# A change to a kernel

A Trainium2 kernel in raw Bass. Each change is traced through the code before it is run; then its result is given, and at the end why.

## The inputs

From the reference program:

~~~python
D_MODEL = 1024
BATCH = 1
SEQ = 512
DEPTH = 1
GRID_W = 64
CTX_LEN = 256
CHUNK = 128
RET_HEADS = 4
RET_DK = 128
RET_DV = 128
ML_HEADS = 4
ML_DH = 128
RET_W = RET_HEADS * RET_DK
RET_VW = RET_HEADS * RET_DV
ML_W = ML_HEADS * ML_DH
N_ML_GATES = 4 * ML_HEADS
FFN_HIDDEN = -((-8 * D_MODEL) // (3 * 256)) * 256
ROPE_BASE = 10000.0
EPS = 1e-6
IN_WIDTHS = (RET_W, RET_W, RET_VW, RET_VW, ML_W, ML_W, ML_W, ML_W, N_ML_GATES, D_MODEL, D_MODEL)
IN_COLS = sum(IN_WIDTHS)
DEPTH_2 = 4
N_MIXERS = 3
N_A = (DEPTH_2 + 2) // 3
N_B = (DEPTH_2 + 1) // 3
N_C = DEPTH_2 // 3
NORM_EPS = 1e-6
Q_BLOCK = 128
NEG_INF = -1e30
MOD_GAIN = 0.5
A_HEADS = 8
A_Q_RANK = 512
A_KV_RANK = 256
A_NOPE = 128
A_ROPE = 64
A_VDIM = 128
A_WIDTH = A_HEADS * A_VDIM
A_IN = A_Q_RANK + A_KV_RANK + A_ROPE + A_WIDTH
B_HEADS = 16
B_KV_HEADS = 4
B_GROUP = B_HEADS // B_KV_HEADS
B_HDIM = 64
B_WINDOW = 128
B_BLOCK = 128
B_WIDTH = B_HEADS * B_HDIM
B_KVW = B_KV_HEADS * B_HDIM
C_WIDTH = D_MODEL
def setup_inputs(seed=0):
    out = dict(first_inputs(seed))
    for name, value in second_inputs(seed + 1).items():
        if name != "x":
            out[name + "_2"] = value
    return out
def setup_inputs(seed=0):
    import zlib
    import numpy as np
    out = dict(_drawn_inputs(seed))
    spreads = {}
    factors = {'norm1_gain': 5.105,
     'norm2_gain': 8.0,
     'g_pre_2': 7.23,
     'g_post_2': 8.0,
     'a_g_q_2': 8.0,
     'a_g_kv_2': 8.0,
     'b_sink_2': 8.0,
     'c_conv_b_2': 5.258,
     'c_f_freq_2': 8.0}
    for name, (base, spread) in spreads.items():
        noise = np.random.default_rng([zlib.crc32(name.encode()), seed]).standard_normal(out[name].shape)
        drawn = base * np.exp(spread * noise) if base else spread * noise
        out[name] = __import__('jax').numpy.asarray(drawn.astype(out[name].dtype))
    for name, factor in factors.items():
        out[name] = (out[name] * factor).astype(out[name].dtype)
    return out
~~~

## The kernel

This version passes the check below. Parts that the changes do not touch are left out, as marked.

~~~python
import math
from collections import deque
from contextlib import ExitStack
import numpy as np
import concourse.bass as bass
from concourse import mybir
F32 = mybir.dt.float32
F32R = mybir.dt.float32r
ALU = mybir.AluOpType
ACT = mybir.ActivationFunctionType
AX = mybir.AxisListType
P = 128
D = 1024
KD = 8
NC_, NX = 256, 512
T = NC_ + NX
SEGS = ((0, NC_), (NC_, T))
CSEG, XSEG = SEGS[:1], SEGS[1:]
# ... lines 19 to 32 left out
        self.sem, self.n, self.at, self.counted = sem, 0, {}, False
    def up(self, *names, by=1):
        if not self.counted:
            self.n += by
            for x in names:
                self.at[x] = self.n
                if isinstance(x, Place):
                    x.by = self
        return self.sem, by
    def of(self, name):
        return self.sem, self.at[name] if self.counted else self.at.get(name, 0)
class Place:
    def __init__(self, i, prev):
        self.i, self.prev, self.by = i, prev, None
class Ring:
    def __init__(self, n):
        self.free = deque((i, None) for i in range(n))
    def take(self):
        return Place(*self.free.popleft())
    def claim(self, i):
        x = next(x for x in self.free if x[0] == i)
        self.free.remove(x)
        return Place(*x)
    def drop(self, *places):
        for x in places:
            self.free.append((x.i, x))
class Gate:
    def __init__(self, engine):
        self.engine, self.top = engine, {}
    def wait_ge(self, sem, n):
        if n > self.top.get(sem.name, 0):
            self.top[sem.name] = n
            if self.engine is not None:
                self.engine.wait_ge(sem, n)
# ... lines 67 to 73 left out
    def __init__(self, nk, rhs, src, groups, off, tok=0):
        self.nk, self.rhs, self.src, self.groups, self.off, self.tok = nk, rhs, src, groups, off, tok
        self.banks, self.blocks, self.warm = [], {}, []
def build_program(nc, I, O):
    ctx = ExitStack()
    made = [0]
    def sb(shape, dt=F32, name="t", stack=None):
# ... lines 81 to 84 left out
    pe = Signal(sem("pe_stage_done"))
    act = Signal(sem("act_stage_done"))
    dve = Signal(sem("dve_stage_done"))
# ... lines 88 to 91 left out
    def dmas(name, n=1):
        x = [Signal(sem(f"{name}{i}")) for i in range(n)]
        landed.extend(x)
        return x
    def emptied(place):
        return place.prev.by.of(place.prev) if place.prev and place.prev.by else (pe.sem, 0)
    NR, NS, AHEAD, NM, NT, NE = 3, 3, 2, 2, 6, 6
# ... lines 99 to 113 left out
    MODX = sb([P, 144], name="modx")
    MODC = sb([P, 144], name="modc")
    COEF = sb([P, 160], name="coef")
    TMP = sb([P, NT, T], name="tmp")
# ... lines 118 to 120 left out
    ps = ctx.enter_context(nc.psum_tensor("ps", [P, 8, 512], F32))
    psf = ps[:, :, :].rearrange("p a b -> p (a b)")
    xpark = nc.dram_tensor("xpark", (P, KD, T), F32, kind="Internal").ap()
    upark = nc.dram_tensor("upark", (24, P, T), F32, kind="Internal").ap()
    wall = I["wall"]
    s0 = ExitStack()
    EARLY = sb([P, NE, SLOT], name="early", stack=s0)
# ... lines 128 to 133 left out
    HH = sb([P, KD, T], F32R, "hh", sH)
    HL = sb([P, KD, T], F32R, "hl", sH)
    H = (HH, HL)
# ... lines 137 to 145 left out
    CS = sb([P, 2, NX], name="cs", stack=s2)
# ... lines 147 to 163 left out
    CS2 = sb([P, 2, NX], name="cs2", stack=sX)
# ... lines 165 to 181 left out
    Q2 = sb([P, 2, 2, T], F32R, "q2", sS)
    KG = [sb([P, 2, T], F32R, "kg", sS) for _ in range(2)]
# ... lines 184 to 213 left out
    s_raw, s_mod, s_early = dmas("raw", NR), dmas("mod", NM), dmas("early", NE)
    s_cc, s_cols, s_cb, s_cs, s_mask, s_wd = (dmas(x)[0] for x in ("cc", "cols", "cb", "cs", "mask", "wd"))
    s_x, s_tmp, s_ptmp = dmas("x", KD), dmas("tmp", NT), dmas("ptmp", NT)
    s_ctx, s_cs2, s_out, s_fw = (dmas(x)[0] for x in ("ctx", "cs2", "out", "fw"))
    s_park = dict(zip((0, NC_), dmas("park", 2)))
    s_up, s_u = dmas("upark", NT), dmas("u", 6)
    s_w3, s_del, s_tab, s_tc = dmas("w3", 2), dmas("del", 2), dmas("tab", 4), dmas("times")[0]
    order = []
    banks, tmps = Ring(8), Ring(NT)
    mring, smr = Ring(NM), Ring(4)
    def stage(kind, *args):
        order.append((kind, args))
    def latent_tiles(base):
# ... lines 227 to 244 left out
        tile.blocks[k] = (m, (wt["at"] % 8) * P)
# ... lines 246 to 274 left out
    last_tile, up_slot, cq_free = {}, {}, {}
# ... lines 276 to 282 left out
        while key not in summed:
# ... lines 284 to 310 left out
    def spread(main, extra):
        n, at = len(main), 0
        for i, f in enumerate(main):
            f()
            to = (i + 1) * len(extra) // n
# ... lines 316 to 322 stand in the diff
        def step(k):
            if k == 0:
                g.banks = [banks.claim(i) for i in at] or [banks.take() for _ in range(tok // 2 if tok else len(groups))]
            block(g, k, 2 if tok else 1)
            stage("tokens" if tok else "product", g, k)
            if k == nk - 1:
                pump(pumps)
                evac(g)
        return [lambda k=k: step(k) for k in range(nk)]
    def wide_stages(n, nk, rhs, src, groups, evac, off=0, warm=()):
# ... lines 333 to 345 left out
    class Two:
# ... lines 347 to 362 left out
        def context(self, i, k):
            g = self.ctx_tiles[i]
            if k == 0:
                g.banks = [banks.take()]
            m, c = g.blocks[k] = self.main_tiles[i].blocks[k]
            wt["cap"] = wt["limit"]
            wt["end"][m] = (g, k)
            stage("product", g, k)
            if c == SLOT - P:
                give(m)
    def play(stages):
        for f in stages:
            f()
    def chunks_of(a, b):
        return [(c0, min(b, c0 + 512)) for c0 in range(a, b, 512)]
    def rms_stages(rid, X, src, a, b, width, nk):
        cs = chunks_of(a, b)
        bk = [banks.take() for _ in cs]
# ... lines 381 to 385 left out
        R = tmps.take()
# ... lines 387 to 420 left out
    tH = norm_stages(0, [[(s_x[k], "x")] for k in range(KD)], SEGS, (COEF[:, 8:16], COEF[:, 0:8]),
# ... lines 422 to 428 left out
    def v_stages(ph, pair):
# ... lines 430 to 438 left out
        return tile_stages(KD, H, tH, None, evac, tok=6, warm=first)
    def rope_stages(g, i, cs, cs_mark, scale, swap, hi, lo, name, free, later):
        b = g.banks[i]
        a_, c_ = g.groups[i]
# ... lines 443 to 454 stand in the diff
        stage("rope_plain", g, b, ps[:, b.i, :], scale, j, m, dst, name, place)
        banks.drop(b)
        tmps.drop(j, m)
    def kq_stages(ph, h, rot):
# ... lines 459 to 509 left out
        rs, bk = {}, {}
# ... lines 511 to 571 left out
        bk = [banks.take() for _ in range(2)]
# ... lines 573 to 703 left out
        play(tile_stages(KD, H, mH, XSEG, ev_out(c), off=NC_, warm=() if c else [(None, 9)]))
# ... lines 705 to 708 left out
    R = rms_stages(1, F, x1, NC_, T, D, KD)
    tH = norm_stages(1, x1, XSEG, (COEF[:, 0:8],), (MODX[:, 24:32],), (dve, "coef2"), NC_, R, (act, ("rstd", 1)), (pe, last_tile["x1"]))
# ... lines 711 to 767 left out
                last_tile["ffn", half] = g
# ... lines 769 to 780 left out
    def first_in(evac):
        sums, t = entry["sums"], entry["last"]
        bk = [[banks.take()] for _ in range(2)]
        stage("gain_sum", bk[0][0], sums[0], t)
        R = tmps.take()
# ... lines 786 to 789 left out
        sx, sc, both = normed(0)
# ... lines 791 to 811 left out
        for n, (i, k) in enumerate(first.steps):
            first.context(i, k)
            if n % KD == KD - 1:
                ahead(min(wt["at"] // 8 + AHEAD, wt["limit"]))
# ... lines 816 to 833 stand in the diff
        stage("out_take", l, k, a, b, g, j, att_end)
# ... lines 835 to 853 left out
        src = out_begin(l, tO, att_end, XSEG)
# ... lines 855 to 858 left out
        bk, R = [banks.take()], tmps.take()
# ... lines 860 to 868 left out
    def cross(before, l, first, leave, n):
        tO, att_end = before
        q = l - 1
        c0, c = 48 + 24 * l, 32 + 32 * l
        need(f"sh{l}")
        need(f"sc{l}")
        src = out_begin(q, tO, att_end, SEGS)
# ... lines 876 to 893 left out
        R = tmps.take()
        def rest(i):
            for k in range(KD):
                last.context(i, k)
# ... lines 898 to 943 left out
        at = {0: (COEF[:, c + 8:c + 16], MODC[:, c0:c0 + 8], (pe, last.ctx_tiles[5])), NC_: (COEF[:, c:c + 8], MODX[:, c0:c0 + 8], (pe, last.main_tiles[5]))}
# ... lines 945 to 989 left out
    def silu_evac(l, c):
        def evac(g):
            t = [tmps.take() for _ in g.groups]
            stage("silu", l, c, g, t)
            banks.drop(*g.banks)
            tmps.drop(*t)
# ... lines 996 to 1015 stand in the diff
            t = tmps.take()
            stage("exp", u, s, u["bk"][s], u["sm"], t)
            banks.drop(*u["bk"][s])
            u["t"].append(t)
# ... lines 1020 to 1032 left out
        def multiply(self):
# ... lines 1034 to 1042 left out
            self.ptr.drop(p)
            if 2 * c + n == len(u["keys"]) and u["done"]:
                stage("take", u)
                banks.drop(u["box"]["b"])
# ... lines 1047 to 1054 stand in the diff
            self.multiply()
            if n:
# ... lines 1057 to 1066 left out
            for f in rests:
                f()
# ... lines 1069 to 1090 stand in the diff
        def cq(c):
            def evac(g):
# ... lines 1093 to 1095 left out
        tH, done = enter(gr, cq)
# ... lines 1097 to 1102 left out
        def latent_norm(base, nk, segs, width, gain, squares):
            a, b = segs[0][0], segs[-1][1]
            rid, cs = ("lat", l, base), chunks_of(a, b)
# ... lines 1106 to 1109 left out
            R = tmps.take()
# ... lines 1111 to 1124 left out
        play(tile_stages(KD, H, tH, gr, cq(3)))
        squares = latent_squares(0, 4, gr)
# ... lines 1127 to 1134 stand in the diff
        box = {}
        def gate(c):
# ... lines 1137 to 1150 left out
        free = [(dve, ("half", l, 6)), *att_free, *[(pe, ("w", m)) for m in slot_of if slot_of[m][0] >= NS]]
        ptr = Ring(4)
        att = Attend(ptr)
# ... lines 1154 to 1220 left out
    def two_in(before, l, evac):
        sx, sc, tH = normed(l)
# ... lines 1223 to 1235 left out
        tail_weights[l] = [(pe, ("w", m)) for m in slot_of if slot_of[m][0] >= NS]
        wt["six"] = 0
# ... lines 1238 to 1245 stand in the diff
        kb, qb = Ring(2), Ring(2)
        b2 = {}
        def make_v():
            def evac(g):
# ... lines 1250 to 1256 stand in the diff
                b2["kg", n] = p
                dst = [KG[x][:, p.i, :] for x in range(2)]
                for i, (a, b) in enumerate(g.groups):
                    if a == NC_:
                        rope_stages(g, i, CS2, (s_cs2, "cs2"), None, SW32, dst[0][:, a:b], dst[1][:, a:b], ("kg", l, n), (p, free), att.later)
                    else:
                        stage("split", g, g.banks[i], ps[:, g.banks[i].i, 0:b - a], dst[0][:, a:b], dst[1][:, a:b], None, ("kgc", l, n), p, free)
                        banks.drop(g.banks[i])
            play(tile_stages(KD, H, tH, SEGS, evac, at=att.spare()[0:2]))
        def make_q(n):
# ... lines 1267 to 1274 stand in the diff
            for q0 in (2, 4, 0):
                bx = {}
                for i in range(2):
# ... lines 1278 to 1280 left out
                    keys = [0, 1] + ([] if qt < 2 else list(range(2 + b0, 3 + b1)))
# ... lines 1282 to 1294 stand in the diff
                kb.drop(k)
# ... lines 1296 to 1313 left out
    def table(name, seg, g, k, c0, c1):
        n = SEG[seg][1]
        h = n // 2
        nk, width, base = (h // P, n, 0) if name == "fwd" else (n // P, h, 2 * (h // P) * n)
        at = base + (g * nk + k) * width
        return TAB[seg][:, at + c0:at + c1]
    def hyena(l, before, att_free):
        plain.update(i for i, x in enumerate(tiles) if isinstance(x, tuple) and x[0] in ("long", "short"))
# ... lines 1322 to 1352 left out
        tH = two_in(before, l, conv)
# ... lines 1354 to 1358 left out
        for base in range(6, 24, 6):
# ... lines 1360 to 1509 left out
    start_free = [(dve, ("ffn", 1, 7)), (pe, last_tile["ffn", 1])]
# ... lines 1511 to 1514 left out
    before = mla(0, 0, enter_0, True, start_free)
    before = swa(1, before, tail(0))
    before = hyena(2, before, tail(1))
# ... lines 1518 to 1521 left out
    before = mla(3, 1, enter_3, False, tail(2))
# ... lines 1523 to 1527 left out
    def wait_all(w, *marks):
        for m in marks:
            if m is None:
                continue
            if isinstance(m, Place):
                w.wait_ge(*emptied(m))
            elif isinstance(m, tuple) and isinstance(m[0], Signal):
                w.wait_ge(*m[0].of(m[1]))
            else:
                wait_all(w, *m)
# ... lines 1538 to 1541 left out
    def tensor_program(e, w):
# ... lines 1543 to 1546 left out
        def warm(place, *paced):
            w.wait_ge(*act.of("zeror"))
            w.wait_ge(*emptied(place))
            for mark, n in paced:
                wait_all(w, mark)
                for _ in range(n):
                    e.matmul(ps[:, place.i, :], zeror[:, :], onesr[:, 0:1].broadcast_to([P, 512]), start=True, stop=True)
# ... lines 1554 to 1594 left out
        def done(x, g, k, last):
            names = [("w", m) for m in ends.get((g, k), [])] + ([g] if last else [])
            if names:
                x.then_inc(*pe.up(*names))
        def product(g, k):
# ... lines 1600 to 1603 left out
            for (a, b), p in zip(g.groups, g.banks):
                if k == 0:
                    w.wait_ge(*emptied(p))
                R = (g.rhs[0][:, k, a - g.off:b - g.off], g.rhs[1][:, k, a - g.off:b - g.off])
                x = mm3(ps[:, p.i, 0:b - a], L, R, k == 0, k == g.nk - 1)
            done(x, g, k, k == g.nk - 1)
        def tokens(g, k):
# ... lines 1611 to 1613 left out
            R = weights_at(g, k, 2)
# ... lines 1615 to 1690 left out
        def score(u, s, bk, sm):
            l, h = u["l"], u["h"]
            wait_all(w, bk)
            base = bk[0].i * 512
            if u["kind"] == "mla":
# ... lines 1696 to 1707 left out
                for o, c0, c1 in parts:
                    mm3(o, (QN[i][0][:, q], QN[i][1][:, q]), (KN[0][:, i, c0:c1], KN[1][:, i, c0:c1]), True, False)
                    e.matmul(o, u["qr"][:, q], KR[0][:, c0:c1], start=False, stop=False)
                for o, c0, c1 in parts:
# ... lines 1712 to 1732 stand in the diff
                    x = e.matmul(o2, q, k[1][:, c0:c1], start=False, stop=True)
            x.then_inc(*pe.up(("score", l, h, u["qt"], s), *(u["free"] if s else [])))
        def turn(u, c, n, b, p):
            w.wait_ge(*emptied(b))
            last = 2 * c + n == len(u["keys"])
            for q in range(n):
                for s in range(2):
                    w.wait_ge(*dve.of(("prob", u["l"], u["h"], u["qt"], s)))
                    o = (2 * q + s) * P
                    x = e.transpose(ps[:, b.i, o:o + P], TMP[:, u["t"][s].i, (2 * c + q) * P:(2 * c + q + 1) * P], ident[:, :])
            x.then_inc(*pe.up(("turn", u["l"], u["h"], u["qt"], c), *(u["t"] if last else [])))
# ... lines 1744 to 1823 left out
        do = {"shift": shift, "zeros": zeros, "sum_squares": sum_squares, "gain_sum": gain_sum, "plain_sum": plain_sum, "product": product, "tokens": tokens, "r_score": r_score, "r_value": r_value,
              "head_sq": head_sq, "ml_cols": ml_cols, "ml_max": ml_max, "m_score": m_score, "m_value": m_value, "m_den": m_den, "m_out": m_out,
              "out_sum": out_sum, "score": score, "turn": turn, "value": value, "net_in": net_in, "net_2": net_2, "filter": filter_,
              "tab": tab, "z_turn": z_turn, "forward": forward, "inverse": inverse}
# ... lines 1828 to 1830 left out
    def scalar_program(e, w):
        A = e.activation
# ... lines 1833 to 1868 left out
        def weights(m):
# ... lines 1870 to 1876 left out
        def coef1():
            w.wait_ge(*s_cols.of("cols"))
            A(LGT, col("decay", 0, 8), ACT.Abs).then_inc(*act.up("lg0"))
# ... lines 1880 to 1886 left out
        def split(g, b, src, hi, lo, scale, name, place, extra=None):
            wait_all(w, (pe, g), place, extra)
            A(hi, src, ACT.Copy, scale=1.0 if scale is None else scale).then_inc(*act.up(name))
# ... lines 1890 to 1898 stand in the diff
        def evict(g, b, src, dst, scale, name, place):
            wait_all(w, (pe, g), place)
            A(dst, src, ACT.Copy, scale=scale).then_inc(*act.up(name, b))
        def rope_plain(g, b, src, scale, j, m, dst, name, place):
# ... lines 1903 to 1905 left out
            x.then_inc(*act.up(("rot", name)))
        def decay(h):
# ... lines 1908 to 1957 left out
        def m_score(h, t, d, kb, qb, b, m, span):
            c0, c1, dg = span
            tm = TMP[:, m.i, 0:NX]
# ... lines 1961 to 1990 left out
        def merge_split(c, g):
            wait_all(w, (dve, ("merge", c)), (pe, g))
            A(HH[:, c, 0:NX], F[:, c, 0:NX], ACT.Copy, scale=0.5).then_inc(*act.up(("Hm", c)))
# ... lines 1994 to 1996 left out
        def ffn_split(half, jj, t):
            w.wait_ge(*dve.of(("fu", half, jj)))
            if jj == 0:
# ... lines 2000 to 2006 stand in the diff
            A(MSK2[:, :], TMP[:, t.i, 0:384], ACT.Copy).then_inc(*act.up("setup2", t))
        def cq(l, c, g, free):
            wait_all(w, (pe, g), free)
            for i, ((a, b), p) in enumerate(zip(g.groups, g.banks)):
                A(CQ[:, c, a:b], ps[:, p.i, 0:b - a], ACT.Copy).then_inc(*act.up(("cq", l, c, a), p))
# ... lines 2012 to 2037 left out
        def turn(u, c, n, b, p):
            wait_all(w, (pe, ("turn", u["l"], u["h"], u["qt"], c)), p, u["ptfree"])
            A(PT[:, p.i, 0:256 * n], ps[:, b.i, 0:256 * n], ACT.Copy).then_inc(*act.up(("pt", u["l"], u["h"], u["qt"], c), b))
        def stack(g, b, src, m, dst, name, free):
            wait_all(w, (pe, g) if g else (dve, ("roped", name)), free)
            for s in range(2):
                x = A(dst[0:64, s, :], src[64 * s:64 * s + 64, :], ACT.Copy)
            x.then_inc(*act.up(name))
# ... lines 2046 to 2109 left out
        do = {"begin": begin, "square": square, "rstd": rstd, "norm_a": norm_a, "weights": weights, "coef1": coef1, "cond2s": cond2s,
              "split": split, "rope": rope, "rope_split": rope_split, "evict": evict, "rope_plain": rope_plain, "decay": decay, "r_out": r_out,
              "head_sq": head_sq, "head_rstd": head_rstd, "ret_gate": ret_gate, "gates": gates, "ml_logf": ml_logf, "ml_cols": ml_cols, "ml_max": ml_max,
              "m_score": m_score, "m_den": m_den, "ml_gate": ml_gate, "y_split": y_split, "merge": merge,
              "merge_split": merge_split, "ffn_gate": ffn_gate, "ffn_split": ffn_split, "setup2": setup2, "cq": cq, "rope_raw": rope_raw,
              "raw_copy": raw_copy, "silu": silu, "half": half, "exp": exp, "turn": turn, "stack": stack, "v_twice": v_twice, "o_split": o_split, "out_take": out_take,
# ... lines 2116 to 2119 left out
    def vector_program(e, w):
        TT, TS, STT = e.tensor_tensor, e.tensor_scalar, e.scalar_tensor_tensor
# ... lines 2122 to 2166 left out
        def coef1():
# ... lines 2168 to 2186 left out
        def norm_b(gen, k, segs, B_, off, t, *last):
# ... lines 2188 to 2193 left out
        def weights_lo(m):
# ... lines 2195 to 2199 left out
        def split(g, b, src, hi, lo, scale, name, place, extra=None):
            w.wait_ge(*act.of(name))
            if scale is None:
                x = TT(lo, src, hi.bitcast(F32), ALU.subtract)
            else:
                x = STT(lo, src, scale, hi.bitcast(F32), ALU.mult, ALU.subtract)
            x.then_inc(*dve.up(name, b))
# ... lines 2207 to 2220 stand in the diff
        def rope_split(m, n, hi, lo, name, free):
            w.wait_ge(*act.of(name))
            TT(lo, TMP[:, m.i, 0:n], hi.bitcast(F32), ALU.subtract).then_inc(*dve.up(name, m))
        def rope_plain(g, b, src, scale, j, m, dst, name, place):
            rot, tm = TMP[:, j.i, 0:NX], TMP[:, m.i, 0:NX]
            wait_all(w, (act, ("rot", name)), (s_cs, "cs"), m)
            STT(tm, src, scale, CS[:, 0, :], ALU.mult, ALU.mult).then_inc(*dve.up(("rope0", name), b))
            TT(rot, rot, CS[:, 1, :], ALU.mult).then_inc(*dve.up(("rope1", name)))
# ... lines 2229 to 2231 left out
        def decay(h):
# ... lines 2233 to 2240 left out
        def r_score(h, t, kb, qb, b, m):
            if t < 2:
                WDS = WD2[:, h % 2, :]
                wait_all(w, (dve, ("wd", h)), m)
                c1, c2 = 256 + 640 - P * t, P - P * t
                TT(TMP[:, m.i, 0:NX], WDS[:, c1:c1 + NX], WDS[:, c2:c2 + NX], ALU.add).then_inc(*dve.up(("rd", h, t)))
        def r_weigh(h, t, b, m, p):
            w.wait_ge(*pe.of(("r_score", h, t)))
            wait_all(w, p)
            c1 = 256 + 384 - P * (t - 2)
# ... lines 2251 to 2259 left out
        def ret_gate(c, g, b, t):
            tm = TMP[:, t.i, 0:NX]
# ... lines 2262 to 2373 left out
        def ffn_gate(half, jj, u, t):
            tm = TMP[:, t.i, 0:NX]
# ... lines 2376 to 2399 left out
        def square_add(c, sums, t):
# ... lines 2401 to 2408 left out
            else:
                for i in range(2):
                    w.wait_ge(*dve.of(("sqa", i, c - 1)))
# ... lines 2412 to 2418 stand in the diff
            w.wait_ge(*dve.of(("modsum", f"sc{l}")))
            STT(COEF[:, c:c + 8], MODX[:, c0 + 8:c0 + 16], 1.0, col("g_pre", 8 * l, 8), ALU.add, ALU.mult)
            STT(COEF[:, c + 8:c + 16], MODC[:, c0 + 8:c0 + 16], 1.0, col("g_pre", 8 * l, 8), ALU.add, ALU.mult).then_inc(*dve.up(("coef_in", l)))
# ... lines 2422 to 2443 left out
        def rope_raw(g, b, src, m, r, dst, name):
            rot, tm = TMP[:, r.i, 0:NX], TMP[:, m.i, 0:NX]
# ... lines 2446 to 2456 left out
        def silu(l, c, g, t):
            for (a, b), p, x in zip(g.groups, g.banks, t):
                wait_all(w, h_done[l][a])
                w.wait_ge(*s_park[a].of(("park", l)))
                tm = TMP[:, x.i, 0:b - a]
# ... lines 2462 to 2498 left out
        def stack(g, b, src, m, dst, name, free):
            w.wait_ge(*act.of(name))
            for s in range(2):
                x = TT(dst[64:128, s, :], src[64 * s:64 * s + 64, :], dst[0:64, s, :].bitcast(F32), ALU.subtract)
            x.then_inc(*dve.up(name, b if g else m))
        def take(u):
            l, h, q0, n = u["l"], u["h"], u["q0"], u["n"]
            a, p = q0 * P, u["box"]["b"]
            w.wait_ge(*pe.of(("value", l, h, u["qt"], (len(u["keys"]) - 1) // 2)))
            for x, _ in u["segs"]:
                w.wait_ge(*dve.of(("silu", l, h, x)))
            if u["kind"] == "swa":
                for hh in range(2):
                    f = F[64 * hh:64 * hh + 64, h, a:a + n * P].rearrange("p (q c) -> p q c", c=P)
                    o = ps[64 * hh:64 * hh + 64, p.i, 0:256 * n].rearrange("p (q h c) -> p q h c", h=2, c=P)[:, :, hh, :]
                    x = TT(f, f, o, ALU.mult)
            else:
                x = TT(F[:, h, a:a + 256 * n], F[:, h, a:a + 256 * n], ps[:, p.i, 0:256 * n], ALU.mult)
            x.then_inc(*dve.up(("take", l, h, q0), p))
# ... lines 2518 to 2581 left out
        def conv_out(m, o, n, seg, q, s0, gs, ib):
            h, nt = n // 2, n // P
# ... lines 2584 to 2597 left out
            for c in range(2):
                w.wait_ge(*dve.of(("cp", m, o, c)))
                w.wait_ge(*s_u[gs.i + 3 * (1 - seg)].of(("in", gs)))
                TT(uu[c], uu[c], US[seg][gs.i][:, c, :], ALU.mult).then_inc(*dve.up(("conv", m, o, c), *([gs] if c else [])))
        def z_out(l, m, a, n, q, s0):
            for c in range(2):
                i = 2 * q + c
                w.wait_ge(*dve.of(("conv", m, 1, c)))
                w.wait_ge(*dve.of(("silu", l, i, a)))
                TT(F[:, i, a:a + n], F[:, i, a:a + n], US[1 - m // 4][s0.i][:, c, :], ALU.mult).then_inc(*dve.up(("z_out", m, c), *([s0] if c else [])))
        do = {"begin": begin, "early": early, "mod": mod, "modsum": modsum, "cond2s": cond2s, "coef1": coef1, "norm_a": norm_a,
              "norm_b": norm_b, "weights_lo": weights_lo, "split": split, "rope": rope, "rope_add": rope_add, "rope_split": rope_split,
              "rope_plain": rope_plain, "decay": decay, "r_score": r_score, "r_weigh": r_weigh, "head_scale": head_scale, "ret_gate": ret_gate,
              "ml_logf": ml_logf, "ml_scan": ml_scan, "ml_cols": ml_cols, "m_score": m_score, "m_weigh": m_weigh, "m_sum": m_sum,
              "m_out": m_out, "ml_gate": ml_gate, "y_split": y_split, "merge": merge, "merge_split": merge_split, "residual1": residual1,
              "coef2": coef2, "ffn_gate": ffn_gate, "ffn_split": ffn_split, "ffn_out": ffn_out, "final_gain": final_gain, "coef_gain": coef_gain, "square_add": square_add, "setup2": setup2,
# ... lines 2614 to 2620 left out
    def pool_program(e, w):
        def begin():
# ... lines 2623 to 2633 left out
        def early(k):
# ... lines 2635 to 2638 left out
        def cond2(j):
            w.wait_ge(*dve.of(("mod", j)))
            e.dma_start(cb[:, :, :], I["cb2"]).then_inc(*s_cb.up("cb2", by=16))
        def decay(h):
            if h == 0:
                e.dma_start(REL[:, :], I["rel"]).then_inc(*s_wd.up("rel", by=16))
        def ctx_in():
            w.wait_ge(*dve.of(("Hm", 7)))
            for k in range(KD):
                e.dma_start(F[:, k, 0:NC_], I["ctx2"][k]).then_inc(*s_ctx.up("ctx", by=16))
# ... lines 2649 to 2655 stand in the diff
            wait_all(w, src)
            e.dma_start(xpark[:, k, a:b], F[:, k, a:b]).then_inc(*s_park[a].up(("park", l), by=16))
        def fw_in(free):
            wait_all(w, free)
            e.dma_start(FW[:, :, :], I["fw"]).then_inc(*s_fw.up("fw", by=16))
            t0, _ = CAT["tcol"]
            for a, b in SEGS:
                nt, at = (b - a) // P, a // P
                for k in range(nt):
                    odd, k2 = k // (nt // 2), k % (nt // 2)
                    for r in range(2):
                        c = t0 + at + 2 * k2 + r
                        e.dma_start(TC[64 * r:64 * r + 64, at + k:at + k + 1], I["cols"][odd:P:2, c:c + 1], allow_slow_non_contiguous=True).then_inc(*s_tc.up("tc", by=16))
        def conv3_park(c, t, a, b):
            w.wait_ge(*dve.of(("conv3", c, a)))
            e.dma_start(upark[c, :, a:b], TMP[:, t.i, a:b]).then_inc(*s_up[t.i].up(t, *(("up", c, x) for x in (0, NC_) if a <= x < b), by=16))
        def fold(m, o, n, s, sl):
            h = n // 2
            u = US[int(n == NX)][s.i][:, 1, :]
            wait_all(w, sl, (s_u[s.i + 3 * (n == NC_)], ("in", s)) if o == 0 else (dve, ("conv", m, 0, 1)))
# ... lines 2676 to 2682 stand in the diff
                do[kind](*args)
    def sync_program(e, w):
        def begin():
            for n in range(0, 2 * KD, 2):
                if n >= NE:
                    w.wait_ge(*pe.of(("shift", (n - NE) // 2)))
                e.dma_start(EARLY[:, n % NE, :], I["wm0"][n // 2]).then_inc(*s_early[n % NE].up(("early", n), by=16))
        def coef1():
# ... lines 2691 to 2693 left out
        def weights(m):
# ... lines 2695 to 2698 left out
        def tile_parts(m):
# ... lines 2700 to 2717 left out
            for odd in range(2):
                for r in range(2):
                    for i in range(2):
                        if s[0] == "long":
                            dst = out[64 * r:64 * r + 64, :].rearrange("p (b k f) -> p b k f", b=2, k=4)[:, :, 2 * odd + i, :]
                            src = wall[232 + 2 * s[1] + i][odd:P:2, 512 * r:512 * r + 256].rearrange("p (b f) -> p b f", b=2)
                        else:
                            dst = out[64 * r:64 * r + 64, (2 * i + odd) * P:(2 * i + odd + 1) * P]
                            src = wall[244][odd:P:2, 512 * i + 256 * r:512 * i + 256 * r + P]
                        parts.append((dst, src))
            return parts
# ... lines 2729 to 2735 stand in the diff
            for x in (0, NC_):
                w.wait_ge(*s_park[x].of(("park", l)))
            wait_all(w, att_end)
            e.dma_start(XB[:, k, a:b], xpark[:, k, a:b]).then_inc(*s_x[k].up(("xb", l), by=16))
        def out(l, k):
            w.wait_ge(*dve.of(("xn", l, k, NC_)))
            e.dma_start(O["out"][k], F[:, k, NC_:T]).then_inc(*s_out.up("out", by=16))
        def net_in(a, b, z, bk):
            wait_all(w, z)
            e.dma_start(TMP[0:33, z.i, 0:b - a], I["zt"][:, a:b]).then_inc(*s_tmp[z.i].up(("z", a), by=16))
# ... lines 2746 to 2752 left out
        def u_in(seg, i, q, s, free):
            a, n = SEG[seg]
            wait_all(w, s, free)
            for c in range(2):
                t = 8 * i + 2 * q + c
                w.wait_ge(*s_up[up_slot[t, a]].of(("up", t, a)))
                e.dma_start(US[seg][s.i][:, c, :], upark[t, :, a:a + n]).then_inc(*s_u[s.i + 3 * (1 - seg)].up(("in", s), by=16))
        def tables_in(seg):
# ... lines 2761 to 2763 left out
            fwd, inv = TAB[seg][:, 0:2 * nk * n], TAB[seg][:, 2 * nk * n:4 * nk * n]
            e.dma_start(fwd.rearrange("p (g f) -> p g f", f=n)[:, :, 0:h], I[f"fwd{seg}"].rearrange("p (g f) -> p g f", f=n)[:, :, 0:h]).then_inc(
# ... lines 2766 to 2772 stand in the diff
                do[kind](*args)
        w.wait_ge(*s_out.of("out"))
# ... lines 2775 to 3006 left out
~~~

## The check

Each version is built for the chip and then run in the instruction-level simulator with its race detector on. The run must end, and the outputs must be finite and agree with the reference within bounds. A version can fail by a data race, a semaphore race, a deadlock, NaN or inf, wrong values, a read of memory that it has not written, or a refusal by the build. The simulator fills memory that was never written with NaN and refuses most reads of bytes that still belong to an earlier tile. The race detector takes semaphore waits and drains, with what follows from them, as order. Queue order serves between TensorE's matmuls and transposes, except in the row-tile case below; on another engine it does not order a compute instruction's write after an earlier compute instruction's read, whatever the distance. It also counts as data races, when nothing orders them, two engines on one PSUM bank and 32-partition quadrant, reads included; two matmuls from different row tiles of one tiling mode into one bank and quadrant; and two Pool instructions in which different Q7 cores both read or both write the same 16 partitions, the cores being counted from each operand's start partition. A wait on an engine's compute instruction covers its earlier compute instructions. Most reads of SBUF or PSUM bytes last written under another tensor's name are refused, padding included.

## Change 1, to the kernel above

~~~diff
--- before.py
+++ after.py
@@ -316,7 +316,7 @@
             for x in extra[at:to]:
                 x()
             at = to
-    idle_before = {"out": 9, "head": 10, "tile": 17}
+    idle_before = {"out": 9, "head": 10}
     def tile_stages(nk, rhs, src, groups, evac, off=0, tok=0, pumps=1, warm=(), at=()):
         g = Tile(nk, rhs, src, groups, off, tok)
         g.warm = warm
@@ -443,12 +443,14 @@
         j, m = tmps.take(), tmps.take()
         stage("rope", g, b, ps[:, b.i, 0:c_ - a_], cs, cs_mark, scale, swap, j, m, name)
         banks.drop(b)
-        def rest():
+        def turn():
             stage("rope_add", c_ - a_, cs, j, m, name)
             tmps.drop(j)
+        def halves():
             stage("rope_split", m, c_ - a_, hi, lo, name, free)
             tmps.drop(m)
-        later(rest)
+        later(turn)
+        later(halves, 1)
     def rope_plain(g, i, scale, dst, name, place):
         b = g.banks[i]
         j, m = tmps.take(), tmps.take()
@@ -816,18 +818,19 @@
         h_done[0] = {a: (dve, ("H", (10, a), KD - 1)) for a in (0, NC_)}
         for i in range(3):
             evac(i)(first.ctx_tiles[i])
+        stage("rope2_in")
         def final():
+            yield
             R = tmps.take()
             stage("rstd", [(2, NC_, T, D, XSEG, bk[1], R, (pe, "plain_sum"))])
             banks.drop(*bk[1])
             for k in range(KD):
+                if k == 4:
+                    yield
                 stage("final_gain", k, R, [R] if k == KD - 1 else [])
                 stage("park", 0, k, NC_, T, [(dve, ("xf", k))])
             tmps.drop(R)
-            t = tmps.take()
-            stage("setup2", t)
-            tmps.drop(t)
-        return both, final
+        return both, final()
     def out_take(l, k, g, att_end, ja):
         a, b = g.groups[0][0], g.groups[-1][1]
         j = tmps.take() if k else ja
@@ -996,20 +999,27 @@
         return evac
     class Attend:
         def __init__(self, ptr):
-            self.ptr, self.before, self.chunk, self.nt, self.n, self.rests = ptr, None, None, 0, 0, None
+            self.ptr, self.before, self.chunk, self.nt, self.n = ptr, None, None, 0, 0
+            self.rests, self.side = deque(), [0, 0]
         def spare(self):
             if self.n == 0:
                 return ()
             return 13 - self.ob, 5 - self.nt % 2, 4 + self.nt % 2
-        def later(self, f):
+        def later(self, f, n=0):
             if self.before is None:
                 f()
             else:
-                self.rests.append(f)
+                while len(self.rests) <= n:
+                    self.rests.append([])
+                self.rests[n].append(f)
         def scores(self, u):
             u["sm"], u["bk"], u["t"] = smr.take(), [], []
             for s in range(2):
-                u["bk"].append(tuple(banks.claim(2 * s + i) for i in range(1 if u["w"] == 256 else 2)))
+                if u["w"] > 512:
+                    u["bk"].append((banks.claim(2 * s), banks.claim(2 * s + 1)))
+                else:
+                    u["bk"].append((banks.claim(2 * s + self.side[s]),))
+                    self.side[s] = 1 - self.side[s]
                 stage("score", u, s, u["bk"][s], u["sm"])
             stage("bias", u, u["sm"])
         def exps(self, u, s):
@@ -1047,8 +1057,8 @@
                 for ring, place in u["drops"]:
                     ring.drop(place)
         def push(self, u):
-            b, rests = self.before, self.rests or ()
-            self.before, self.rests = u, []
+            b, rests = self.before, self.rests.popleft() if self.rests else ()
+            self.before = u
             n = (len(b["keys"]) + 1) // 2 if b else 0
             if u:
                 self.scores(u)
@@ -1069,22 +1079,29 @@
         def flush(self):
             self.push(None)
             self.multiply()
-    def stacked(g, i, dst, name, free, later):
+    def stacked(g, i, dst, name, free, later, context=None):
         a, b = g.groups[i]
         bank = g.banks[i]
         if a == NC_:
             j, m = tmps.take(), tmps.take()
             stage("rope", g, bank, ps[:, bank.i, 0:NX], CS2, (s_cs2, "cs2"), None, SW32, j, m, name)
             banks.drop(bank)
-            def rest():
+            def turn():
                 stage("rope_add", NX, CS2, j, m, name)
                 tmps.drop(j)
+            def stack():
                 stage("stack", None, None, TMP[:, m.i, 0:NX], m, dst[:, :, a:b], name, free)
                 tmps.drop(m)
-            later(rest)
+            later(turn)
+            later(stack, 1)
         else:
-            stage("stack", g, bank, ps[:, bank.i, 0:b - a], None, dst[:, :, a:b], name, free)
-            banks.drop(bank)
+            def stack():
+                stage("stack", g, bank, ps[:, bank.i, 0:b - a], None, dst[:, :, a:b], name, free)
+                banks.drop(bank)
+            if context:
+                context(stack)
+            else:
+                stack()
     def mla(l, j, enter, with_ctx, att_free):
         cq_free[l] = att_free
         gr = SEGS if with_ctx else XSEG
@@ -1127,8 +1144,11 @@
         play(tile_stages(KD, H, tH, SEGS, cq(4)))
         latent_norm(0, 4, gr, 512, col("gq", 4 * j, 4), squares)
         if done:
-            done()
+            next(done)
+            next(done)
         play(tile_stages(KD, H, tH, SEGS, cq(5)))
+        if done:
+            next(done, None)
         squares = latent_squares(4, 2, SEGS)
         play(tile_stages(KD, H, tH, SEGS, ev_kr))
         latent_norm(4, 2, SEGS, 256, col("gkv", 2 * j, 2), squares)
@@ -1238,8 +1258,12 @@
         return tH
     def swa(l, before, att_free):
         tH = two_in(before, l, lambda c: silu_evac(l, c))
-        for c in range(6, 8):
-            play(tile_stages(KD, H, tH, SEGS, silu_evac(l, c)))
+        t = tmps.take()
+        stage("mask_in", t)
+        play(tile_stages(KD, H, tH, SEGS, silu_evac(l, 6)))
+        stage("setup2", t)
+        tmps.drop(t)
+        play(tile_stages(KD, H, tH, SEGS, silu_evac(l, 7)))
         ptr = Ring(4)
         att = Attend(ptr)
         free = [*att_free, *tail_weights[l]]
@@ -1250,7 +1274,7 @@
                 for i in range(3):
                     stage("v_twice", l, g, g.banks[i], i, free)
                     banks.drop(g.banks[i])
-            play(tile_stages(KD, H, tH, None, evac, tok=6))
+            play(tile_stages(KD, H, tH, None, evac, tok=6, at=(5, 6, 7)))
         def make_k(n):
             def evac(g):
                 p = kb.take()
@@ -1267,8 +1291,9 @@
             def evac(g):
                 q = qb.take()
                 b2["q2", n] = q
-                for i, (a, b) in enumerate(g.groups):
-                    stacked(g, i, Q2[:, q.i, :, :], ("q2" if a == NC_ else "q2c", l, n), (q, free), att.later)
+                for i, (a, b) in reversed(list(enumerate(g.groups))):
+                    later = att.later if n % 2 == 0 else lambda f, n=0: att.later(f)
+                    stacked(g, i, Q2[:, q.i, :, :], ("q2" if a == NC_ else "q2c", l, n), (q, free), later, later)
             play(tile_stages(KD, H, tH, SEGS, evac, at=att.spare()[0:2]))
         def attend_tile(tile):
             q, k = b2["q2", tile], b2["kg", tile // 2]
@@ -1282,13 +1307,13 @@
                     end = q0 == 0 and i == 1
                     att.push({"l": l, "kind": "swa", "h": tile, "qt": qt, "i": i, "keys": keys, "box": bx, "done": i == 1, "q0": q0, "n": 2,
                               "pair": 0, "v": V4[:, :, tile // 2 * P:tile // 2 * P + P], "q": Q2[:, q.i, :, :], "k": [KG[x][:, k.i, :] for x in range(2)],
-                              "scale": 0.125, "f0": 256, "w": P * len(keys),
+                              "scale": 0.125, "f0": 256 if len(keys) > 4 else 0, "w": P * len(keys),
                               "cols": (NC_ + b0 * P, NC_ + (b1 + 1) * P, (b0 + 1 - j) * P), "grp": tile // 2, "segs": SEGS,
                               "free": [q] + ([k] if tile % 2 else []) if end else [],
                               "ptfree": free, "vfree": None, "drops": []})
                     if qt == 3 and tile < 7:
                         make_q(tile + 1)
-                    if qt == 5 and tile % 2 == 0 and tile < 6:
+                    if qt == 4 and tile % 2 == 0 and tile < 6:
                         make_k(tile // 2 + 1)
             qb.drop(q)
             if tile % 2:
@@ -1712,21 +1737,20 @@
                     x = e.matmul(o, u["qr"][:, q], KR[1][:, c0:c1], start=False, stop=True)
             else:
                 qt = u["qt"]
-                if qt == 2 and h == 0 and s == 0:
-                    warm(bk[0], (None, idle_before["tile"]))
                 w.wait_ge(*dve.of(("q2", l, h)))
                 w.wait_ge(*dve.of(("q2c", l, h)))
                 w.wait_ge(*dve.of(("kg", l, u["grp"])))
                 w.wait_ge(*dve.of(("kgc", l, u["grp"])))
                 q = u["q"][:, s, qt * P:qt * P + P]
                 k = u["k"]
-                o = psf[:, base + 256:base + 512]
+                f0 = u["f0"]
+                o = psf[:, base + f0:base + f0 + 256]
                 e.matmul(o, q, k[0][:, 0:NC_], start=True, stop=False)
                 if qt >= 2:
                     w.wait_ge(*act.of("setup2"))
                     c0, c1, m0 = u["cols"]
-                    o2 = psf[:, base + 512:base + 512 + c1 - c0]
-                    e.matmul(o2, q, k[0][:, c0:c1], start=True, stop=False)
+                    o2 = psf[:, base + f0 + 256:base + f0 + 256 + c1 - c0]
+                    e.matmul(o2, q, k[0][:, c0:c1], start=f0 > 0, stop=False)
                     e.matmul(o2, identr[:, :], MSK2[:, m0:m0 + c1 - c0], start=False, stop=False)
                 x = e.matmul(o, q, k[1][:, 0:NC_], start=False, stop=True)
                 if qt >= 2:
@@ -1890,9 +1914,11 @@
         def rope(g, b, src, cs, cs_mark, scale, swap, j, m, name):
             n = src.shape[1]
             wait_all(w, (pe, g), j)
-            for d, s, c in swap:
+            for i, (d, s, c) in enumerate(swap):
+                if i == len(swap) - 1:
+                    w.wait_ge(*dve.of(("rope0", name)))
                 x = A(TMP[d:d + c, j.i, 0:n], src[s:s + c, :], ACT.Copy, scale=1.0 if scale is None else scale)
-            x.then_inc(*act.up(("rot", name)))
+            x.then_inc(*act.up(("rot", name), b))
         def rope_split(m, n, hi, lo, name, free):
             wait_all(w, (dve, ("roped", name)), free)
             A(hi, TMP[:, m.i, 0:n], ACT.Copy).then_inc(*act.up(name))
@@ -2000,7 +2026,6 @@
                 wait_all(w, (pe, last_tile["ffn", 0]) if half else (pe, last_tile["x1"]))
             A(HB[0][:, jj, :], TMP[:, t.i, 0:NX], ACT.Copy).then_inc(*act.up(("hid", half, jj)))
         def setup2(t):
-            wait_all(w, (pe, last_tile["ffn", 1]))
             w.wait_ge(*pool.of("ident"))
             A(identr[:, :], ident[:, :], ACT.Copy).then_inc(*act.up("identr"))
             w.wait_ge(*s_ptmp[t.i].of("amask"))
@@ -2207,14 +2232,16 @@
         def rope(g, b, src, cs, cs_mark, scale, swap, j, m, name):
             n = src.shape[1]
             tm = TMP[:, m.i, 0:n]
-            wait_all(w, (act, ("rot", name)), cs_mark, m)
+            wait_all(w, (pe, g), cs_mark, m)
             if scale is None:
                 x = TT(tm, src, cs[:, 0, :], ALU.mult)
             else:
                 x = STT(tm, src, scale, cs[:, 0, :], ALU.mult, ALU.mult)
-            x.then_inc(*dve.up(("rope0", name), b))
+            x.then_inc(*dve.up(("rope0", name)))
         def rope_add(n, cs, j, m, name):
             rot, tm = TMP[:, j.i, 0:n], TMP[:, m.i, 0:n]
+            w.wait_ge(*act.of(("rot", name)))
+            w.wait_ge(*dve.of(("rope0", name)))
             TT(rot, rot, cs[:, 1, :], ALU.mult).then_inc(*dve.up(("rope1", name)))
             w.wait_ge(*dve.of(("rope1", name)))
             TT(tm, tm, rot, ALU.add).then_inc(*dve.up(("roped", name), j))
@@ -2412,7 +2439,6 @@
                 STT(a, x, g, a, ALU.mult, ALU.add).then_inc(*dve.up(("sqa", 0, c)))
                 TT(b, b, x, ALU.add).then_inc(*dve.up(("sqa", 1, c), t))
         def setup2(t):
-            wait_all(w, (pe, last_tile["ffn", 1]))
             TS(NSINK[:, :], col("sink", 0, 16), -1.0, None, ALU.mult).then_inc(*dve.up("nsink"))
         def coef_in(l):
             c0, c = 48 + 24 * l, 32 + 32 * l
@@ -2649,7 +2675,7 @@
         def residual1(c, g, b, t):
             wait_all(w, t)
             e.dma_start(TMP[:, t.i, 0:NX], I["x1"][c, :, NC_:T]).then_inc(*s_ptmp[t.i].up(("x0", c), by=16))
-        def setup2(t):
+        def mask_in(t):
             wait_all(w, t)
             e.dma_start(TMP[:, t.i, 0:384], I["amask"]).then_inc(*s_ptmp[t.i].up("amask", by=16))
         def park(l, k, a, b, src):
@@ -2676,7 +2702,7 @@
             for g in range(2):
                 x = e.tensor_tensor(fold_at(n, sl, 1)[:, h * g:h * g + h], u[:, 0:h], u[:, h:n][:, ::-1], (ALU.add, ALU.subtract)[g])
             x.then_inc(*pool.up(("fold", m, o)))
-        do = {"begin": begin, "early": early, "cond2": cond2, "decay": decay, "ctx_in": ctx_in, "residual1": residual1, "setup2": setup2, "park": park,
+        do = {"begin": begin, "early": early, "cond2": cond2, "decay": decay, "ctx_in": ctx_in, "residual1": residual1, "mask_in": mask_in, "park": park,
               "fw_in": fw_in, "conv3_park": conv3_park, "fold": fold}
         for kind, args in order:
             if kind in do:
@@ -2729,7 +2755,7 @@
         def mod(j, c, slot, both):
             wait_all(w, slot)
             e.dma_start(mraw[:, slot.i, :], I["wmod"][j - 8]).then_inc(*s_mod[slot.i].up(j, by=16))
-        def setup2(t):
+        def rope2_in():
             wait_all(w, (pe, last_tile["ffn", 1]))
             e.dma_start(CS2[:, :, :], I["rope2"]).then_inc(*s_cs2.up("cs2", by=16))
         def fetch_x(l, k, a, b, att_end):
@@ -2766,7 +2792,7 @@
                 *s_tab[2 * seg].up(("fwd", seg), by=16))
             e.dma_start(inv.rearrange("p (g f) -> p g f", g=2)[:, :, 0:nk * h], I[f"inv{seg}"].rearrange("p (g f) -> p g f", g=2)[:, :, 0:nk * h]).then_inc(
                 *s_tab[2 * seg + 1].up(("inv", seg), by=16))
-        do = {"begin": begin, "coef1": coef1, "weights": weights, "mod": mod, "setup2": setup2, "fetch_x": fetch_x, "out": out,
+        do = {"begin": begin, "coef1": coef1, "weights": weights, "mod": mod, "rope2_in": rope2_in, "fetch_x": fetch_x, "out": out,
               "net_in": net_in, "w3_in": w3_in, "u_in": u_in, "tables_in": tables_in}
         for kind, args in order:
             if kind in do:
~~~

### Trace

1. The hunks, in order.
   - `idle_before` loses `"tile"`, and `score` loses the `warm` call that used it.
   - `rope_stages` and `stacked` split `rest` into `turn` (`rope_add`, drops j) and a second part (drops m), queued by `later(f)` and `later(f, 1)`.
   - `final` becomes a generator; `setup2` leaves it and `rope2_in` is added (CS2, `s_cs2`).
   - `Attend` gets a deque of `rests` and a `side` per score half; units with w <= 512 claim one bank `2*s+side`.
   - Context `stack` is deferred, which holds its bank longer.
   - `mla` steps the generator three times.
   - `swa` issues `mask_in` and `setup2`; V takes banks 5, 6, 7; Q groups are reversed; `f0` becomes 0 for up to 4 keys; `make_k` moves to qt 4.
   - `score` addresses use `f0`.
   - ScalarE `rope` waits for `rope0` before its last copy and now releases bank b.
   - VectorE `rope` waits on `(pe, g)` instead of `(act, ("rot", name))`; `rope_add` gains waits on `rot` and `rope0`.
   - `setup2` loses its wait on `last_tile["ffn", 1]`; the pool and sync tables are renamed.

2. `idle_before`. The only printed reader of `"tile"` was the removed line `warm(bk[0], (None, idle_before["tile"]))`. That call also waited on `emptied(place)`, but `wait_all(w, bk)` above it does the same for every place in `bk`. This closes.

3. The generator. The first `next(done)` stops at the opening `yield` and emits nothing. The second emits `rstd`, drops `bk[1]`, and emits k = 0..3 of `final_gain` and `park`. `next(done, None)` emits k = 4..7, with `[R]` released at k = 7. All eight columns are emitted once, and `return both, final()` hands over the generator object that `next` needs. Does R, now held across the product tile of `cq(5)`, starve `tmps`? One of six slots is held, and the printed lines show nothing near that limit there. No fault is found.

4. `setup2`. The pool issues `amask` into `TMP[:, t.i, 0:384]` and marks `s_ptmp[t.i]`; ScalarE waits `s_ptmp[t.i].of("amask")`, then copies to MSK2 and releases t. The same t goes from `mask_in` to `setup2`, and it is not dropped between them. The lost FFN wait guarded bytes that the FFN used; `swa` runs after the whole of `mla(0, ...)`, whose `XSEG` inputs were made after that FFN, so those matmuls are long complete through the dependences. `score` still waits `act.of("setup2")` for qt >= 2. CS2 keeps its own FFN wait in `rope2_in`.

5. Score addressing. For qt = 0, keys = 2, w = 256, f0 = 0: `o` covers columns 0..255 of one bank. With 4 keys, w = 512, f0 = 0: `o` is 0..255 and `o2` is 256..511 of the same bank. Would a second `start=True` spoil `o`? `start=f0 > 0` gives False here. The Trainium skill's PSUM page states that the first matmul's flag clears the whole bank's bits and that a later unflagged matmul overwrites where the bit is clear, so `o2` starts afresh and `o` keeps accumulating. With 5 keys, w = 640, f0 = 256: `o` is 256..511 of the first bank, and `o2` is 512..895, entirely in the second, with start True. Whether `bias` and `exp` take `u["f0"]` lies in omitted lines.

6. Deferred parts. For tile 0, `make_q(1)` follows push(qt 3). n is odd, so the lambda puts turn, stack and the context stack all in slot 0, and push(qt 4) runs them, freeing j and m. `make_k(1)` follows push(qt 4): turn runs in push(qt 5) and halves in push(qt 0). For tile 1, `make_q(2)` uses slots 0 and 1, run at push(qt 4) and push(qt 5), with no `make_k`. So at most one such pair is outstanding, and the pushes of qt 0 and 1 finish everything before the next tile reads. The last q and k are made long before `flush`, so nothing queued by `swa` is left in the deque. Any callers of `rope_stages` inside omitted lines must pass a `later` that accepts a second argument; those lines are not printed.

7. VectorE and ScalarE `rope`. Old order: ScalarE copied every swap piece out of `src`, incremented `rot`, and VectorE waited on `rot` before reading `src`. Now VectorE has `wait_all(w, (pe, g), cs_mark, m)` followed by `TT(tm, src, cs[:, 0, :], ALU.mult)`, a read of `ps[:, b.i, 0:n]` over all 128 partitions.
   ScalarE has `wait_all(w, (pe, g), j)`, then the copies of `src[s:s + c, :]`, and only when `i == len(swap) - 1` does it execute `w.wait_ge(*dve.of(("rope0", name)))`.

8. Take `make_k(0)` with its latent group: n = 512, one bank, `SW32`. `swap` rotates halves, so it has more than one piece; a piece within 32 rows of a 64-wide head would give four. Copies 0..len-2 start once PE has finished g and slot j is empty. VectorE's multiply starts once PE has finished g, CS2 has landed and slot m is empty. Question: does anything order those two readers?
   - The `rope0` wait stands after the early copies on ScalarE's queue, so it orders only the last copy after the multiply.
   - The multiply waits on no `rot` increment; that wait moved to `rope_add`.
   - j and m are different `TMP` places, and their earlier users say nothing about this bank.
   - `(pe, g)` orders both after the matmul, not against each other.
   So a ScalarE read of a quadrant and a VectorE read of the same bank and quadrant are unordered. The skill's PSUM page says that ScalarE-read with VectorE-read on one bank and quadrant raises the collision, and the check counts reads. This does not close.

9. The rest of the rope change. The last copy comes after `rope0`, so `rot` marks b after both engines are done, and the bank's release is right. `rope_add` waits on both engines before writing `rot` and `tm`. Only the early copies are uncovered.

10. Forecast. The early ScalarE copies against VectorE's first multiply form an unordered PSUM bank conflict in every `rope` stage, whatever the schedule. The generator and mask moves appear sound; hidden callers and bank claims are lesser doubts. The version is expected to be stopped by the race detector.

Verdict before the run: it fails with a data race (chance of passing: 8 in 100).

### Result

The version failed with a data race.

~~~text
PsumBankConflict: PSUM bank conflict (core 0): DVE READ(ps) and the earlier Activation READ(ps) both use PSUM bank 4, partitions 0-31, and nothing orders them: the earlier instruction is Activation instruction #577 and engine DVE is only synchronized with Activation instructions through #575.
Prior Instruction I-2642 : ACT Activation out=[dt.float32@tmp_16_set+150528:[[4608, 32], [1, 512]]] in=[dt.float32@ps_set+2048:[[4096, 32], [1, 512]], 0, 1, 0] func=ActivationFunctionType.Copy 
Current Instruction I-7080 : DVE TensorTensor wait:S[pe_stage_done]>=368 out=[dt.float32@tmp_16_set:[[4608, 128], [1, 512]]] in=[dt.float32@ps_set+2048:[[4096, 128], [1, 512]], dt.float32@cs2_43_set:[[1024, 128], [1, 512]]] op=AluOpType.mult  update:S[dve_stage_done]++1
~~~

## Why change 1 failed

Another version passed the same check. Against the failing version (the hunks that bear on the fault; one other is left out):

~~~diff
--- before.py
+++ after.py
@@ -216,7 +216,7 @@
     s_x, s_tmp, s_ptmp = dmas("x", KD), dmas("tmp", NT), dmas("ptmp", NT)
     s_ctx, s_cs2, s_out, s_fw = (dmas(x)[0] for x in ("ctx", "cs2", "out", "fw"))
     s_park = dict(zip((0, NC_), dmas("park", 2)))
-    s_up, s_u = dmas("upark", NT), dmas("u", 6)
+    s_up, s_u, s_rot = dmas("upark", NT), dmas("u", 6), dmas("rot", NT)
     s_w3, s_del, s_tab, s_tc = dmas("w3", 2), dmas("del", 2), dmas("tab", 4), dmas("times")[0]
     order = []
     banks, tmps = Ring(8), Ring(NT)
@@ -1912,13 +1912,8 @@
             wait_all(w, (pe, g), place, extra)
             A(hi, src, ACT.Copy, scale=1.0 if scale is None else scale).then_inc(*act.up(name))
         def rope(g, b, src, cs, cs_mark, scale, swap, j, m, name):
-            n = src.shape[1]
-            wait_all(w, (pe, g), j)
-            for i, (d, s, c) in enumerate(swap):
-                if i == len(swap) - 1:
-                    w.wait_ge(*dve.of(("rope0", name)))
-                x = A(TMP[d:d + c, j.i, 0:n], src[s:s + c, :], ACT.Copy, scale=1.0 if scale is None else scale)
-            x.then_inc(*act.up(("rot", name), b))
+            wait_all(w, (pe, g), m)
+            A(TMP[:, m.i, 0:src.shape[1]], src, ACT.Copy).then_inc(*act.up(("rope", name), b))
         def rope_split(m, n, hi, lo, name, free):
             wait_all(w, (dve, ("roped", name)), free)
             A(hi, TMP[:, m.i, 0:n], ACT.Copy).then_inc(*act.up(name))
@@ -2229,20 +2224,12 @@
             else:
                 x = STT(lo, src, scale, hi.bitcast(F32), ALU.mult, ALU.subtract)
             x.then_inc(*dve.up(name, b))
-        def rope(g, b, src, cs, cs_mark, scale, swap, j, m, name):
-            n = src.shape[1]
-            tm = TMP[:, m.i, 0:n]
-            wait_all(w, (pe, g), cs_mark, m)
-            if scale is None:
-                x = TT(tm, src, cs[:, 0, :], ALU.mult)
-            else:
-                x = STT(tm, src, scale, cs[:, 0, :], ALU.mult, ALU.mult)
-            x.then_inc(*dve.up(("rope0", name)))
         def rope_add(n, cs, j, m, name):
             rot, tm = TMP[:, j.i, 0:n], TMP[:, m.i, 0:n]
-            w.wait_ge(*act.of(("rot", name)))
+            wait_all(w, (s_rot[j.i], ("rot", name)), (act, ("rope", name)), (s_cs2, "cs2"))
+            TT(tm, tm, cs[:, 0, :], ALU.mult).then_inc(*dve.up(("rope0", name)))
+            TT(rot, rot, cs[:, 1, :], ALU.mult).then_inc(*dve.up(("rope1", name)))
             w.wait_ge(*dve.of(("rope0", name)))
-            TT(rot, rot, cs[:, 1, :], ALU.mult).then_inc(*dve.up(("rope1", name)))
             w.wait_ge(*dve.of(("rope1", name)))
             TT(tm, tm, rot, ALU.add).then_inc(*dve.up(("roped", name), j))
         def rope_split(m, n, hi, lo, name, free):
@@ -2632,7 +2619,7 @@
                 w.wait_ge(*dve.of(("silu", l, i, a)))
                 TT(F[:, i, a:a + n], F[:, i, a:a + n], US[1 - m // 4][s0.i][:, c, :], ALU.mult).then_inc(*dve.up(("z_out", m, c), *([s0] if c else [])))
         do = {"begin": begin, "early": early, "mod": mod, "modsum": modsum, "cond2s": cond2s, "coef1": coef1, "norm_a": norm_a,
-              "norm_b": norm_b, "weights_lo": weights_lo, "split": split, "rope": rope, "rope_add": rope_add, "rope_split": rope_split,
+              "norm_b": norm_b, "weights_lo": weights_lo, "split": split, "rope_add": rope_add, "rope_split": rope_split,
               "rope_plain": rope_plain, "decay": decay, "r_score": r_score, "r_weigh": r_weigh, "head_scale": head_scale, "ret_gate": ret_gate,
               "ml_logf": ml_logf, "ml_scan": ml_scan, "ml_cols": ml_cols, "m_score": m_score, "m_weigh": m_weigh, "m_sum": m_sum,
               "m_out": m_out, "ml_gate": ml_gate, "y_split": y_split, "merge": merge, "merge_split": merge_split, "residual1": residual1,
@@ -2758,6 +2745,11 @@
         def rope2_in():
             wait_all(w, (pe, last_tile["ffn", 1]))
             e.dma_start(CS2[:, :, :], I["rope2"]).then_inc(*s_cs2.up("cs2", by=16))
+        def rope(g, b, src, cs, cs_mark, scale, swap, j, m, name):
+            n = src.shape[1]
+            wait_all(w, (act, ("rope", name)), j)
+            for d, s, c in swap:
+                e.dma_start(TMP[d:d + c, j.i, 0:n], TMP[s:s + c, m.i, 0:n]).then_inc(*s_rot[j.i].up(("rot", name), by=16))
         def fetch_x(l, k, a, b, att_end):
             for x in (0, NC_):
                 w.wait_ge(*s_park[x].of(("park", l)))
@@ -2792,7 +2784,7 @@
                 *s_tab[2 * seg].up(("fwd", seg), by=16))
             e.dma_start(inv.rearrange("p (g f) -> p g f", g=2)[:, :, 0:nk * h], I[f"inv{seg}"].rearrange("p (g f) -> p g f", g=2)[:, :, 0:nk * h]).then_inc(
                 *s_tab[2 * seg + 1].up(("inv", seg), by=16))
-        do = {"begin": begin, "coef1": coef1, "weights": weights, "mod": mod, "rope2_in": rope2_in, "fetch_x": fetch_x, "out": out,
+        do = {"begin": begin, "coef1": coef1, "weights": weights, "mod": mod, "rope2_in": rope2_in, "rope": rope, "fetch_x": fetch_x, "out": out,
               "net_in": net_in, "w3_in": w3_in, "u_in": u_in, "tables_in": tables_in}
         for kind, args in order:
             if kind in do:
~~~

The message names the pair: Activation `I-2642` and DVE `I-7080`, both reading `ps`.

Offset 2048 / 512 = bank 4. The DVE instruction reads 128 partitions with `cs2_43_set`, which fits VectorE `rope`'s `TT(tm, src, cs[:, 0, :], ALU.mult)`. The wait shown on it is `pe_stage_done` >= 368; its code waits for `(pe, g)`, `cs_mark` and `m`, and for none of this stage's copies, because the change replaced `(act, ("rot", name))` by `(pe, g)`.

The Activation instruction is one of the early `swap` copies: it reads partitions 0-31 and writes from partition 32 of `TMP` slot 4 (150528 = 32·4608 + 4·768). ScalarE's wait on `rope0` precedes only the last copy, so nothing orders the earlier ones against the multiply. DVE is synchronized through #575 and the copy is #577.

In the passing kernel the `rot` wait put the multiply after all copies.

The repair cures it. ScalarE alone reads the bank, with one copy into `TMP[:, m.i, ...]`. DMAs in `sync_program`, one for each `swap` piece, swap partitions inside SBUF, and VectorE's `rope_add` reads only `TMP` and `cs`, after waiting for `("rope", name)` and `s_rot`.

The deciding rule is the check's, repeated in the message: two engines on one bank and quadrant conflict, reads included. The Trainium skill's PSUM page reports that ScalarE-read with VectorE-read raises `PSUM_COLLISION` and mostly returns wrong data, so a chip is harmed when the reads overlap (not run).

The trace in hindsight. Step 8 decided it: the `rope0` wait "orders only the last copy after the multiply". The message confirms bank-4 reads by ScalarE and VectorE, in different `TMP` slots (4 and 0).



Step 8's piece count for `SW32` was a guess, as the table is left out; the 32-partition copy fits it. Step 5 left `bias` and `exp` open, and step 6 left any unprinted callers of `rope_stages` open. The printed hunks of the repair leave those parts alone and that version passed, which settles them for the simulator only, unless the one hunk left out touches them.

To carry over. When a wait is moved so that a ScalarE and a VectorE instruction both read one PSUM bank, check every instruction of a multi-piece copy against the other engine's read. A wait before the last piece does not cover the earlier pieces.
